# Modulated block mixing mLSTM, causal convolution and sparse attention branches

A Trainium2 kernel in Tile, and a series of changes to it. Each change is traced through the code, then its result is given.

The kernel normalises 256 tokens of width 1024, modulates them from a conditioning vector, runs three branches (mLSTM "a", convolution "b", sparse attention "c"), mixes them through gates and projects the result onto a residual. Most weights arrive by DMA into `raw` tiles and are split into an F32R part and its remainder, so that a product is three matmuls accumulated in PSUM. The PSUM banks form three rings, `mm` (3), `sd` (3) and `ml` (2). Python generators stand for side tasks: `Loom` models engine times and ring slots to decide in which order instructions are written, and `need` forces a task to its end. Tile adds the waits between engines and gives each tile its slot at its first write.

## The inputs

The reference program's inputs, by name, type and shape:

~~~text
x: float32 [1, 256, 1024]
c: float32 [1, 1024]
w_ada: float32 [1, 1024, 3072]
b_ada: float32 [1, 3072]
norm_pre: float32 [1, 1024]
norm_post: float32 [1, 1024]
w_in: float32 [1, 1024, 14880]
b_in: float32 [1, 14880]
mlstm_conv_w: float32 [1, 4, 2048]
mlstm_conv_b: float32 [1, 2048]
mlstm_norm: float32 [1, 1024]
conf_dw_w: float32 [1, 31, 1024]
conf_dw_b: float32 [1, 1024]
conf_ln_g: float32 [1, 1024]
conf_ln_b: float32 [1, 1024]
nsa_cmp_pe: float32 [1, 2, 32, 128]
nsa_cmp_w1: float32 [1, 2, 4096, 256]
nsa_cmp_w2: float32 [1, 2, 256, 128]
w_branch: float32 [1, 3, 1024, 1024]
w_out: float32 [1, 1024, 1024]
~~~

## The kernel

This version passes the check below. Parts that the changes do not touch are left out, as marked.

~~~python
import collections
from contextlib import ExitStack
import numpy as np
import concourse.bass as bass
import concourse.tile as tile
from concourse import mybir
from concourse._compat import with_exitstack
from concourse.masks import make_identity
F32 = mybir.dt.float32
F32R = mybir.dt.float32r
AF = mybir.ActivationFunctionType
OP = mybir.AluOpType
AX = mybir.AxisListType
S = 256
D = 1024
KT = D // 128
H_A = 4
H_C = 8
CONF_K = 31
QK_CONV = 4
N_ADA = 3 * D
SIZES = dict(aq=1024, ak=1024, av=1024, ao=1024, az=1024, ai=4, af=4, ba=1024, bb=1024, bz=1024,
             cq=1024, ckc=256, cvc=256, cks=256, cvs=256, ckw=256, cvw=256, cg=24, cz=1024, mg=3072)
OFF = {}
# ... lines 25 to 28 left out
N_IN = _o
VROW = ("av", "cv", "az", "ao", "mg")
COLS = dict(av=("av",), cv=("cvs", "cvw"), az=("az",), ao=("ao",), mg=("mg",))
ORDER = [(n, 0) for n in ("ckc", "cvc", "cks", "ckw")] + [("cv", 0), ("cv", 1)] + [("cq", i) for i in range(4)]
# ... lines 33 to 40 left out
GROUP = {ng: i for i, ng in enumerate(ORDER)}
AI, AFG, CG, N_MISC = 0, 4, 8, 32
VB_MG = 1024 + 512 + N_MISC
VB_AZ = VB_MG + 3 * D
VB_AO = VB_AZ + D
PAR = {}
_c = 0
for _n, _s in (("c", 8), ("b_ada", 24), ("npre", 8), ("b_ba", 8), ("b_bb", 8), ("npost", 8),
               ("b_in", 2 * len(ORDER)), ("qkw", QK_CONV * 16), ("qkb", 16), ("anorm", 8), ("cw", CONF_K * 8), ("cb", 8),
               ("lng", 8), ("lnb", 8), ("pe", 64), ("w2", 512)):
    PAR[_n] = _c
    _c += _s
NPAR = _c
NEARLY = 56
CATCH = 7
BRANCHES = ((2, "c"), (0, "a"), (1, "b"))
AHEAD = {2: ((0, 1), ()), 0: ((0,), (1,)), 1: ((0, 1), ())}
HEAT = (10, 0)
LEAD = 2
BANKS = dict(mm=3, sd=3, ml=2)
BIG, MID = 10, 3
RAWS, HIS, LOS = 4, 3, 3
GAP = 600.0
SLACK = 250.0
BACKLOG = 1500.0
ROOM = dict(act=900.0, dve=900.0)
class Loom:
    HOP = {"pe": 250.0, "act": 130.0, "dve": 150.0, "dma": 0.0}
    OWN = {"pe": 0.0, "act": 140.0, "dve": 125.0, "dma": 0.0}
    def __init__(self, pin):
# ... lines 71 to 77 left out
        self.table = None
        self.window, self.busy, self.cold = 0, 0.0, False
        self.tasks = []
        self.fill = []
        self.forcing = 0
        self.run = False
    def alloc(self, tile, tag, bufs):
        ring = self.rings.setdefault(tag, dict(free=[0.0] * bufs, live=collections.deque()))
        if not ring["free"]:
            old = ring["live"].popleft()
            ring["free"].append(self.last.get(old, 0.0))
        self.floor[tile.tensor.name] = min(ring["free"])
        ring["free"].remove(min(ring["free"]))
        ring["live"].append(tile.tensor.name)
        return tile
    def drop(self, *tiles):
        for t in tiles:
            for ring in self.rings.values():
                if t.tensor.name in ring["live"]:
                    ring["live"].remove(t.tensor.name)
                    ring["free"].append(self.last.get(t.tensor.name, 0.0))
    def slot(self, tag, n=1):
        while tag in self.rings and len(self.rings[tag]["free"]) < n and not self.forcing:
            yield self.now() + 300
        if tag in self.rings and len(self.rings[tag]["free"]) >= n:
            yield sorted(self.rings[tag]["free"])[n - 1] + self.HOP["pe"]
    @staticmethod
    def span(ap):
        return ap.offset, ap.offset + sum(n_ * abs(s_) - abs(s_) for s_, n_ in list(ap.ap)[1:]) + 1
# ... lines 107 to 116 left out
    def until(self, engine, *aps):
        return max(self.when(engine, a) for a in aps) + (SLACK if engine == "pe" else 0.0)
# ... lines 119 to 147 left out
    def width(a):
        return int(np.prod(a.shape[1:]))
# ... lines 150 to 178 left out
    def load(self, queue, dst, src):
        self.pin(queue.dma_start(dst, src))
        bytes_ = 128 * 4 * self.width(dst) if dst.shape[0] == 128 else 0
        start = max(self.free["dma"], self.floor.get(dst.tensor.name, 0.0) + 1270)
        self.free["dma"] = end = self.done("dma", start, bytes_ / 400, [dst], [])
        self.due[dst.tensor.name][self.span(dst)] = (end + 900, "dma")
    def room(self, engine):
        return self.free[engine] - ROOM[engine]
    def now(self):
        return self.free["pe"]
    def weave(self):
        while True:
            full = self.free["dve"] > self.now() + BACKLOG
            task = next((t for t in self.tasks if t[0] <= self.now() and not (full and t[3] == 3)), None)
            if task is None:
                break
            self.step(task)
        while self.fill and self.free["dve"] < self.now() + GAP:
            self.step(self.fill[0])
            if self.fill[0][2]:
                self.fill.pop(0)
    def step(self, task):
        try:
            task[0] = next(task[1])
        except StopIteration:
            task[2] = True
            if task in self.tasks:
                self.tasks.remove(task)
    def spawn(self, gen, rank=2):
        task = [0.0, gen, False, rank]
        i = next((i for i, t in enumerate(self.tasks) if t[3] > rank or (t[3] == rank == 1)), len(self.tasks))
        self.tasks.insert(i, task)
        return task
    def need(self, task):
        self.forcing += 1
        while not task[2]:
            self.step(task)
        self.forcing -= 1
    def calm(self, engine, ap):
        yield self.until(engine, ap)
        while self.run and not self.forcing:
            yield self.now() + 300
    def after(self, *tasks):
        for t in tasks:
            while not t[2]:
                if self.forcing:
                    self.need(t)
                else:
                    yield self.now() + 300
class Line:
    def __init__(self, loom, engine, name):
        self.loom, self.engine, self.name = loom, engine, name
    def __getattr__(self, op):
        fn = getattr(self.engine, op)
        return lambda *args, **kw: self.loom.issue(self.name, op, fn, args, kw)
@with_exitstack
def trunk(ctx: ExitStack, tc, xtok, wada, wave0, wgrp, wmisc, w1, wbr, wout, par, vbias, out):
    nc = tc.nc
    const = ctx.enter_context(tc.tile_pool(name="const", bufs=1))
    mid = ctx.enter_context(tc.tile_pool(name="mid", bufs=MID))
    vrow = ctx.enter_context(tc.tile_pool(name="vrow", bufs=2))
    raws = ctx.enter_context(tc.tile_pool(name="raws", bufs=RAWS))
    his = ctx.enter_context(tc.tile_pool(name="his", bufs=HIS))
    los = ctx.enter_context(tc.tile_pool(name="los", bufs=LOS))
    big = ctx.enter_context(tc.tile_pool(name="big", bufs=BIG))
    work = ctx.enter_context(tc.tile_pool(name="work", bufs=2))
    dram = ctx.enter_context(tc.tile_pool(name="dram", bufs=1, space=bass.MemoryType.DRAM))
    psum = ctx.enter_context(tc.tile_pool(name="psum", bufs=4, space=bass.MemoryType.PSUM))
    loom = Loom(tc.keep_in_program_order)
    act, dve, pe = [Line(loom, e, n) for e, n in ((nc.scalar, "act"), (nc.vector, "dve"), (nc.tensor, "pe"))]
    pool = nc.gpsimd
    until, weave, spawn, need, drop = loom.until, loom.weave, loom.spawn, loom.need, loom.drop
    def bigt(name, dt=F32, shape=None):
        return big.tile(shape or [128, KT, S], dt, name=name, tag="big")
    def midt(name, shape):
        return mid.tile(shape, F32, name=name, tag="mid")
    def vbt(name):
        return vrow.tile([128, D], F32, name=name, tag="vb")
    def bank(name, kind="mm"):
        return loom.alloc(psum.tile([128, 512], F32, name=name, tag=kind, bufs=BANKS[kind]), kind, BANKS[kind])
    def ringt(pool_, shape, name, tag, bufs, dt=F32):
        return loom.alloc(pool_.tile(shape, dt, name=name, tag=tag, bufs=bufs), tag, bufs)
    def rawt(shape, name):
        return ringt(raws, shape, name, "raw", RAWS)
    def mm(o, l, r, start, stop, **kw):
        return pe.matmul(o, l, r, start=start, stop=stop, **kw)
    def flip(o, a):
        return pe.transpose(o, a, ident)
    ones = const.tile([128, 128], F32, name="ones")
    pool.memset(ones, 1.0)
    eps = const.tile([128, 1], F32, name="eps")
    pool.memset(eps, 1e-6)
    warm = const.tile([128, 1], F32, name="warm")
    def heat(n):
        ps = bank("ps_heat")
        for _ in range(n):
            mm(ps[:, 0:128], ones, ones, True, True)
        drop(ps)
    x_sb = bigt("x_sb", shape=[128, 2, D])
    p_sb = const.tile([128, NPAR], F32, name="p_sb")
    loom.load(nc.scalar, p_sb[:, 0:NEARLY], par[:, 0:NEARLY])
    for t in range(2):
        loom.load(nc.sync, x_sb[:, t], xtok[:, D * t:D * t + D])
    heat(HEAT[0])
    act.activation(warm, ones[:, 0:1], AF.Sqrt)
    def pc(name, i=0, n=1):
        return p_sb[:, PAR[name] + i:PAR[name] + i + n]
    ident = const.tile([128, 128], F32, name="ident")
    make_identity(nc, ident)
    cb = const.tile([128, D], F32, name="cb")
    def causal(o, rows_ge_cols, fill):
        pool.affine_select(out=o, in_=o, compare_op=OP.is_ge, fill=fill, base=0,
                           pattern=[[-1, 128]] if rows_ge_cols else [[1, 128]],
                           channel_multiplier=1 if rows_ge_cols else -1)
    upper = const.tile([128, 128], F32, name="upper")
    pool.memset(upper, 1.0)
    causal(upper, False, 0.0)
    m_dec = const.tile([128, S], F32, name="m_dec")
    pool.memset(m_dec, 0.0)
    causal(m_dec[:, 0:128], False, 1e30)
    msk0 = const.tile([128, 272], F32, name="msk0")
    msk1 = const.tile([128, 528], F32, name="msk1")
    pool.memset(msk0, 0.0)
    pool.memset(msk1, 0.0)
    for m in (msk0[:, 0:128], msk0[:, 128:256], msk1[:, 0:128], msk1[:, 400:528]):
        causal(m, True, -1e30)
    keep = const.tile([128, 2, 16], F32, name="keep")
    pool.memset(keep, 1.0)
    for m, b, f in ((msk0[:, 256:272], 0, -1e30), (msk1[:, 384:400], 1, -1e30),
                    (keep[:, 0], 0, 0.0), (keep[:, 1], 1, 0.0)):
        pool.affine_select(out=m, in_=m, compare_op=OP.is_ge, fill=f, base=128 * b - 31,
                           pattern=[[-16, 16]], channel_multiplier=1)
    def split(raw, hi, lo):
        yield until("act", raw)
        act.copy(hi, raw)
        yield until("dve", hi)
        dve.tensor_tensor(lo, raw, hi, op=OP.subtract)
    order = []
    vb_a = {}
    def load_vb_a(n):
        vb_a[n] = vbt("vb_" + n)
        at = VB_AZ if n == "az" else VB_AO
        loom.load(nc.sync, vb_a[n], vbias[:, at:at + D].broadcast_to([128, D]))
    for n, i in ORDER:
        if n in ("az", "ao") and i == 0:
            order.append(lambda n=n: load_vb_a(n))
        if n != "mg":
            order.append(("wgrp", (GROUP[n, i],), 2, 1))
    vb_mg = {}
    def load_vb(b):
        vb_mg[b] = vbt("vb_mg")
        loom.load(nc.sync, vb_mg[b], vbias[:, VB_MG + D * b:VB_MG + D * b + D].broadcast_to([128, D]))
    for b, _ in BRANCHES:
        order.append(lambda b=b: load_vb(b))
# ... lines 333 to 336 left out
    vb_kv = const.tile([128, 512 + N_MISC], F32, name="vb_kv")
    wm = work.tile([128, KT * N_MISC], F32, name="wm", tag="mv_")
# ... lines 339 to 369 left out
        def work_():
            yield from split(raw, hi, lo)
            if last:
                drop(raw)
                held[0] -= 1
                prefetch()
        ready.append((key, hi, lo, spawn(work_(), 0)))
    def part(name, *i):
        while (loads or halves) and len(ready) < 1 + LEAD:
            stage()
        key, hi, lo, task = ready.popleft()
        assert key == (name,) + i, (key, name, i)
        need(task)
        return hi, lo
    def rsqrt(v, r, t):
        dve.reciprocal(r, v)
        act.activation(r, r, AF.Sqrt)
        yield until("dve", r)
        dve.tensor_tensor(t, r, v, op=OP.mult)
        dve.scalar_tensor_tensor(t, t, -0.5, r, op0=OP.mult, op1=OP.mult)
        dve.scalar_tensor_tensor(r, t, 1.5, r, op0=OP.add, op1=OP.mult)
    def at_once(gen):
        for _ in gen:
            pass
    xn = bigt("xn")
    xnf = xn.rearrange("p k s -> p (k s)")
    ss, r, v = [work.tile([128, 2], F32, name=f"x{n}", bufs=1) for n in "srv"]
    rrow = const.tile([128, S], F32, name="rrow")
    def evac_late(i):
        act.mul(xn[:, 2 * i:2 * i + 2], ptr[i].rearrange("p (k s) -> p k s", k=2), -0.5)
        drop(ptr[i])
    def evac_x(i, j):
        dve.tensor_tensor(xn[:, 2 * i + j], ptr[i][:, S * j:S * j + S], rrow, op=OP.mult)
        if j:
            drop(ptr[i])
    ptr = [bank("ps_x", "ml")]
    ps_cb = [bank("ps_cb", "sd") for _ in range(2)]
    def flip_x(k, t):
        flip(ptr[k // 2][:, 256 * (k % 2) + 128 * t:256 * (k % 2) + 128 * t + 128], x_sb[:, t, 128 * k:128 * k + 128])
# ... lines 409 to 431 left out
    adac = const.tile([128, 24], F32, name="adac")
    def ada_dot(row, j):
        return dve.scalar_tensor_tensor(row, row, 1.0, cb, op0=OP.mult, op1=OP.mult, accum_out=adac[:, j:j + 1])
# ... lines 435 to 437 left out
    acol = const.tile([128, 8], F32, name="acol")
    bcol = const.tile([128, 8], F32, name="bcol")
# ... lines 440 to 462 left out
            def scale_mm(js):
                for j in js:
                    mm(ps_a[:, 0:128], raw[:, 0, 128 * j:128 * j + 128], pc("c", j).broadcast_to([128, 128]),
                       j == 0, j == KT - 1)
# ... lines 467 to 521 left out
        def w0(f, j, w, x, start, stop):
            c = (f % 4) * 256 + j * 128
            mm(banks[f][:, j * S:(j + 1) * S], w[f // 4][:, c:c + 128], x[:, k], start, stop, skip_group_check=True)
# ... lines 525 to 533 left out
    gather4 = const.tile([128, 32], F32, name="gather4")
# ... lines 535 to 553 left out
    for i in range(3):
        a = gather4 if i else ident[:, 0:32]
        dve.tensor_tensor(gather4, a, ident[:, 32 * i + 32:32 * i + 64], op=OP.add)
    def feat(o, hi, lo, x_hi, x_lo):
        for k in range(KT):
            w = hi[:, k * 128:k * 128 + 128]
# ... lines 560 to 567 left out
    def group_feat(name, i, evac):
        g = GROUP[name, i]
        for j in range(2):
            hi, lo = part("wgrp", g)
            ps = bank("ps_f")
            feat(ps[:, 0:S], hi, lo, h_hi, h_lo)
            evac(2 * i + j, ps[:, 0:S], pc("b_in", 2 * g + j))
# ... lines 575 to 591 left out
    def group_tok(name, c, evac):
        tok(lambda i: ("wgrp", GROUP[name, 2 * c + i]), h_hi, h_lo, evac)
    def evac_fn(dst, fn=AF.Identity):
        def f(t, ps, b):
            act.activation(dst(t), ps, fn, bias=b)
        return f
# ... lines 598 to 612 left out
    def conv_gen():
        for f in range(0, 8, 2):
            if f == 2:
                need(g_u)
            yield from dwconv([u[:, f], u[:, f + 1]], lambda e: u[:, f + e, 1:], CONF_K,
                              lambda j, e: pc("cw", j * 8 + f + e), lambda e: pc("cb", f + e), "acc")
    def fold(a):
        dve.tensor_tensor(a[:, 0:2], a[:, 0:2], a[:, 2:4], op=OP.add)
        dve.tensor_tensor(a[:, 0], a[:, 0], a[:, 1], op=OP.add)
    def lnorm_gen():
# ... lines 623 to 649 left out
        v, r, n = [work.tile([128, 2], F32, name=f"rc{i}", bufs=1) for i in range(3)]
# ... lines 651 to 667 left out
    def conf_tail(y_hi, y_lo):
        for h in range(2):
            yield until("act", u[:, 4 * h + 3, 1:])
            for k in range(4 * h, 4 * h + 4):
                act.activation(u[:, k, 1:], u[:, k, 1:], AF.Silu, bias=pc("lnb", k), scale=pc("lng", k))
            for k in range(4 * h, 4 * h + 4, 2):
                yield until("dve", u[:, k + 1, 1:])
                dve.tensor_tensor(zb[:, k:k + 2], zb[:, k:k + 2], u[:, k:k + 2, 1:], op=OP.mult)
                yield from ysplit(zb, y_hi, y_lo, k)
    def ysplit(y, y_hi, y_lo, k):
        yield until("act", y[:, k:k + 2])
        act.copy(y_hi[:, k:k + 2], y[:, k:k + 2])
        yield until("dve", y_hi[:, k:k + 2])
        dve.tensor_tensor(y_lo[:, k:k + 2], y[:, k:k + 2], y_hi[:, k:k + 2], op=OP.subtract)
    def raw_slot():
        held[1] += 1
        while held[0] + held[1] > RAWS:
            yield loom.now() + 300
    def raw_free(raw):
        drop(raw)
        held[1] -= 1
        prefetch()
    def gate_gen():
        for k in range(0, 8, 2):
            yield from raw_slot()
            raw = rawt([128, 2, D], "a_raw2")
            loom.load(nc.sync, raw, wada[8 + k // 2])
            yield until("dve", raw)
            for i in range(2):
                ada_dot(raw[:, i], 16 + k + i)
                yield loom.now() + 1500
            raw_free(raw)
        gp = const.tile([128, 8], F32, name="gp")
        dve.tensor_tensor(gp, adac[:, 16:24], pc("b_ada", 16, 8), op=OP.add)
        dve.scalar_tensor_tensor(gp, gp, -0.5, pc("npost", 0, 8), op0=OP.mult, op1=OP.mult)
        yield until("pe", gp)
        yield from loom.slot("sd")
        ps = bank("ps_g", "sd")
        flip(ps[0:8, 0:128], gp)
        grow = const.tile([8, 128], F32, name="grow")
        yield until("act", ps)
        act.copy(grow, ps[0:8, 0:128])
        drop(ps)
        scratch = dram.tile([8, 128], F32, name="scratch")
        loom.load(nc.sync, scratch, grow)
        loom.load(nc.sync, gprow, scratch.rearrange("k p -> (k p)")[None, :].broadcast_to([128, D]))
    ckb = bigt("ckb", shape=[128, 2, 1024])
    ckv = ckb[:, 0].rearrange("p (a b c) -> p a b c", a=2, b=2)
    kk = [const.tile([128, 528], F32, name=f"kk{g}") for g in range(2)]
    vtok = midt("vtok", [128, 2, 2, 256])
    vcmp = [const.tile([128, 128], F32R, name=f"vcmp{g}") for g in range(2)]
    for g in range(2):
        pool.memset(vcmp[g].bitcast(F32), 0.0)
    def cmp_gen(j):
# ... lines 722 to 728 left out
        def load(c):
            w = rawt([128, 8, 256], "w1_raw")
            loom.load(nc.sync, w, w1[4 * j + c])
            return w
# ... lines 733 to 745 left out
        yield until("act", ps)
        act.copy(part, ps[:, 0:256])
        drop(ps)
        yield until("pe", part)
        yield from loom.slot("sd")
        ps = bank("ps_c2", "sd")
        for f in range(2):
            mm(ps[:, 32 * f:32 * f + 32], part[:, 128 * f:128 * f + 128], gather4, True, True)
        hid = work.tile([128, 64], F32, name="hid", tag="hid")
        yield until("act", ps)
        act.copy(hid, ps[:, 0:64])
        drop(ps)
        yield until("dve", hid)
        t = work.tile([128, 64], F32, name="gt", tag="gt")
# ... lines 760 to 762 left out
        yield until("act", t)
        act.activation(t, t, AF.Tanh, scale=0.7978845608028654)
        yield until("dve", t)
        dve.tensor_scalar(t, t, 0.5, 0.5, op0=OP.mult, op1=OP.add)
        dve.tensor_tensor(hid, hid, t, op=OP.mult)
        yield until("pe", hid)
        w2 = [pc("w2", (2 * j + f) * 128, 128) for f in range(2)]
        if j == 0:
            yield from loom.slot("sd")
            ps = bank("ps_kc", "sd")
            for f in range(2):
                mm(ps[:, 0:32], w2[f], hid[:, 32 * f:32 * f + 32], f == 0, f == 1)
            yield until("act", ps)
            for g in range(2):
                act.copy(kk[g][:, 384:400], ps[:, 16 * g:16 * g + 16])
            drop(ps)
        else:
            for g in range(2):
                yield from loom.slot("sd")
                ps = bank("ps_vc", "sd")
                for f in range(2):
                    mm(ps[0:16, 0:128], hid[:, 32 * f + 16 * g:32 * f + 16 * g + 16], w2[f], f == 0, f == 1)
                yield until("act", ps)
                for q in (0, 32):
                    act.copy(vcmp[g][q:q + 16, :], ps[0:16, 0:128])
                yield until("dve", vcmp[g])
                dve.tensor_tensor(vcmp[g][64:80, :], ps[0:16, 0:128], vcmp[g][0:16, :], op=OP.subtract)
                drop(ps)
    blk = ckb[:, 1].rearrange("p (a b) -> p a b", a=32)
    pool.memset(blk, 0.0)
    def cmp_both():
        yield from cmp_gen(1)
        yield from cmp_gen(0)
    tokm = const.tile([128, 2, N_MISC], F32, name="tokm")
    gsig = const.tile([128, 2, 24], F32, name="gsig")
    acols = const.tile([128, 2, 4], F32, name="acols")
    thr = const.tile([128, 2, 4], F32, name="thr")
    mrow = const.tile([128, S], F32, name="mrow")
    pool.memset(mrow, 0.0)
    mspread = midt("mspread", [128, 4 * S])
    def misc_gen():
        yield until("pe", wm)
        yield from loom.slot("ml")
        ps = bank("ps_m", "ml")
        for k in range(KT):
            q = k % 4
            mm(ps[32 * q:32 * q + 32, 0:S], wm[:, N_MISC * k:N_MISC * k + N_MISC], h_f[:, k], k < 4, k >= 4,
               tile_position=(0, 32 * q), skip_group_check=True)
        parts_ = ringt(work, [128, S], "parts_", "mu", 1)
        yield until("act", ps)
        act.copy(parts_, ps[:, 0:S])
        drop(ps)
        yield until("pe", parts_)
        yield from loom.slot("ml")
        ps = bank("ps_m", "ml")
        for t in range(2):
            mm(ps[:, N_MISC * t:N_MISC * t + N_MISC], parts_[:, 128 * t:128 * t + 128], gather4, True, True)
        yield until("dve", ps)
        dve.tensor_tensor(tokm, ps[:, 0:2 * N_MISC].rearrange("p (t n) -> p t n", t=2),
                          vb_kv[:, None, 512:].broadcast_to([128, 2, N_MISC]), op=OP.add)
        drop(ps)
        yield until("act", tokm)
# ... lines 825 to 828 left out
        def small(name):
            return work.tile([128, 2, 4], F32, name=name, tag=name, bufs=1)
# ... lines 831 to 877 left out
        scratch = dram.tile([4, S], F32, name="mscr")
# ... lines 879 to 892 left out
    SC = 128.0 ** -0.5
    def nsa_gen(qs, oc, ptc):
        for g in range(2):
            for t in range(2):
                pm = bigt("pm", shape=[128, 4, 528])
                mx = work.tile([128, 3, 4], F32, name="mx", tag="mx")
                def two(ap):
                    w = ap[:, 256:384]
                    return bass.AP(tensor=w.tensor, offset=w.offset, ap=[list(w.ap[0]), [144, 2], [1, 128]])
                def segments(ap):
                    if t == 0:
                        return [ap[:, 256:272], ap[:, 0:128], ap[:, 128:256]]
                    return [ap[:, 384:400], ap[:, 0:256], two(ap)]
# ... lines 906 to 921 left out
                for j in range(4):
# ... lines 923 to 927 left out
                    for i in (1, 2, 0):
                        segs[i].append(dst[i])
                        yield max(until("dve", src[i]), loom.room("dve"))
                        dve.tensor_tensor_reduce(dst[i], src[i], msk[i], scale=1.0, scalar=-1e30, op0=OP.add,
                                                 op1=OP.max, accum_out=mx[:, i, j:j + 1])
                    drop(*src)
                    if t == 1 and j < 3:
                        yield from loom.slot("sd", 2)
                        srcs.append(score(j + 1))
                dve.tensor_scalar(mx, mx, -SC, None, op0=OP.mult)
                sm = work.tile([128, 3, 4], F32, name="sm", tag="sm")
                yield until("act", mx)
                loom.run = True
                for j in range(4):
                    for i in range(3):
                        yield loom.room("act")
                        act.activation(segs[i][j], segs[i][j], AF.Exp, bias=mx[:, i, j:j + 1], scale=SC,
                                       accum_out=sm[:, i, j:j + 1])
                pc_ = pm[:, :, 256:272] if t == 0 else pm[:, :, 384:400]
                loom.run = False
                yield until("dve", sm, pm)
                dve.tensor_tensor(pc_, pc_, keep[:, t, None, :].broadcast_to([128, 4, 16]), op=OP.mult)
                dve.tensor_reduce(sm[:, 0], pc_, axis=AX.X, op=OP.add)
                dve.tensor_scalar(sm, sm, 1e-30, None, op0=OP.max)
# ... lines 952 to 956 left out
                    w = pm[:, :, 256:384]
                    w = bass.AP(tensor=w.tensor, offset=w.offset,
                                ap=[list(w.ap[0]), list(w.ap[1]), [144, 2], [1, 128]])
                    full = [pc_, pm[:, :, 0:256], w]
                for i in range(3):
                    z = sm[:, i, :, None] if len(full[i].shape) == 3 else sm[:, i, :, None, None]
                    dve.tensor_tensor(full[i], full[i], z.broadcast_to(list(full[i].shape)), op=OP.mult)
                    yield loom.room("dve")
                yield until("pe", pm)
                if t == 0:
                    blocks = [(0, 0, 0), (128, 1, 0), (256, 2, 0)]
                else:
                    blocks = [(128, 0, 0), (0, 0, 1), (256, 1, 0), (400, 1, 1), (384, 2, 0)]
                def flips(c, kind, kt):
                    w = 16 if kind == 2 else 128
                    yield from loom.slot("sd")
                    pt = bank("ps_p", "sd")
                    for j in range(4):
                        flip(pt[0:w, 128 * j:128 * j + 128], pm[:, j, c:c + w])
                    yield until("act", pt)
                    if kind == 2:
                        for q in (0, 64):
                            act.copy(ptc[q:q + 16, :], pt[0:16, :])
                        yield until("dve", ptc)
                        dve.tensor_tensor(ptc[32:48, :], pt[0:16, :], ptc[0:16, :], op=OP.subtract)
                        drop(pt)
                        return vcmp[g], ptc
                    p_t = ringt(work, [128, 512], "p_t", "p_t", 2)
                    act.copy(p_t, pt)
                    drop(pt)
                    return vtok[:, kt, kind, 128 * g:128 * g + 128], p_t
                last = yield from flips(*blocks.pop())
                ops = yield from flips(*blocks[0])
                for b in range(len(blocks) + 1):
                    v, p_t = ops
                    if b + 1 < len(blocks):
                        ops = yield from flips(*blocks[b + 1])
                    else:
                        ops = last
                    yield until("pe", p_t)
                    if b == 0:
                        yield from loom.slot("sd")
                        po = bank("ps_o", "sd")
                    mm(po, v, p_t, b == 0, b == len(blocks))
                yield until("act", po)
                act.copy(oc[:, 4 * g:4 * g + 4, 128 * t:128 * t + 128], po.rearrange("p (j q) -> p j q", j=4))
                drop(po)
    def qk_gen(pre, dst, e0, *deps):
        yield from loom.after(*deps)
        yield until("act", pre)
        yield from dwconv([pre[:, 0], pre[:, 1]], lambda e: dst[:, e], QK_CONV,
                          lambda j, e: pc("qkw", 16 * j + e0 + e), lambda e: pc("qkb", e0 + e), "qacc")
        drop(pre)
        yield from loom.calm("act", dst)
        act.activation(dst, dst, AF.Silu)
    st = work.tile([128, 4, 2, 6], F32, name="st", tag="st", bufs=1)
    mv = work.tile([128, 4, 2, 2], F32, name="mv", tag="mv", bufs=1)
    dab = work.tile([128, 4, 2], F32, name="dab", tag="dab", bufs=1)
    def weigh_gen(h, mq, mk, w, *deps):
        yield from loom.after(*deps)
        yield until("pe", mq, mk)
        yield from loom.slot("ml")
        ps = bank("ps_qk", "ml")
        for i in range(2):
            mm(ps[:, 0:256], mk[:, i, 0:128], mq[:, i], i == 0, i == 1)
# ... lines 1022 to 1050 left out
    def hnorm_gen(num, ga):
        f = work.tile([128, 4, 2], F32, name="hf_", tag="hf_", bufs=1)
        v2 = work.tile([128, 4, 2], F32, name="hv_", tag="hv_", bufs=1)
# ... lines 1054 to 1058 left out
        v3 = work.tile([128, 4, 2], F32, name="hw_", tag="hw_", bufs=1)
        v4 = work.tile([128, 4, 2], F32, name="hx_", tag="hx_", bufs=1)
        yield from rsqrt(v2, v3, v4)
        dve.tensor_tensor(f, f, v3, op=OP.mult)
        nb = work.tile([128, 4, 2], F32, name="hb_", tag="hb_", bufs=1)
# ... lines 1064 to 1094 left out
    def evac_kk(slc):
        o = (128, 0) if slc else (256, 400)
        def f(t, ps, b):
            for i in range(2):
                act.activation(kk[t][:, o[i]:o[i] + 128], ps[:, 128 * i:128 * i + 128], AF.Identity, bias=b)
        return f
# ... lines 1101 to 1108 left out
    ptc = const.tile([128, 512], F32R, name="ptc")
    pool.memset(ptc.bitcast(F32), 0.0)
    def nsa_all():
        yield from loom.after(g_cmp, g_misc)
        yield until("pe", *kk)
        yield from nsa_gen(qs, oc, ptc)
    g_nsa = spawn(nsa_all())
    g_head, g_w = [], []
    def silu_gen(h, *deps):
        yield from loom.after(*deps)
        for z in [zb[:, 2 * h:2 * h + 2]] + ([ga[:, t, 256 * h - 256:256 * h + 256] for t in range(2)] if h % 2 else []):
            if h < 3:
                yield from loom.calm("act", z)
            act.activation(z, z, AF.Silu)
# ... lines 1123 to 1126 left out
    for h in range(4):
        qk = work.tile([128, 4, S], F32, name="qk")
# ... lines 1129 to 1136 left out
        w = work.tile([128, 384], F32, name="wt", tag="wt", bufs=1)
        g_w.append(spawn(weigh_gen(h, qk[:, 0:2], qk[:, 2:4], w, *deps), 1))
        if h % 2 == 0:
            v2 = work.tile([128, 2, 2, 257], F32, name="mv_")
            pool.memset(v2[:, :, :, 256:257], 1.0)
            def evac_av(t, ps):
                dve.tensor_tensor(v2[:, :, t, 0:256], ps.rearrange("p (a b) -> p a b", a=2),
                                  vb_av[:, 256 * h:256 * h + 512].rearrange("p (a b) -> p a b", a=2), op=OP.add)
# ... lines 1145 to 1147 left out
            def evac_az(t, ps):
                w_ = slice(256 * h - 256, 256 * h + 256)
                dve.tensor_tensor(ga[:, t, w_], ps, vb_a["az"][:, w_], op=OP.add)
# ... lines 1151 to 1155 left out
    def gated(s, y, *deps):
        yield from loom.after(*deps)
        yield until("dve", s)
        dve.tensor_tensor(y, y, s, op=OP.mult)
        drop(s)
    late_ = []
    def evac_cz(t, ps, b):
        if len(late_) > 1:
            need(late_[-2])
        s = ringt(work, [128, S], "sz", "t256", 2)
        act.activation(s, ps, AF.Silu, bias=b)
        late_.append(spawn(gated(s, oc[:, t]), 1))
    def ao_gate(s, y):
        yield until("act", s)
        act.activation(s, s, AF.Sigmoid)
        yield from gated(s, y, *g_silu)
    for c in range(2):
        sao = midt("sao", [128, 2, 512])
        def evac_ao(t, ps):
            w_ = slice(512 * c, 512 * c + 512)
            dve.tensor_tensor(sao[:, t], ps, vb_a["ao"][:, w_], op=OP.add)
            late_.append(spawn(ao_gate(sao[:, t], ga[:, t, w_]), 1))
        group_tok("ao", c, evac_ao)
    need(g_nsa)
    yc_hi, yc_lo = bigt("yc_hi", F32R), bigt("yc_lo", F32R)
    def split_c():
        for k in range(0, KT, 2):
            while len(late_) < 6 + k:
                yield loom.now() + 300
            yield from loom.after(*late_[4 + k:6 + k])
            yield from ysplit(oc, yc_hi, yc_lo, k)
    g_c = spawn(split_c(), 1)
    for i in range(4):
        group_feat("cz", i, evac_cz)
    gprow = midt("gprow", [128, D])
    need(g_head[-1])
    for t in late_:
        need(t)
    ysides = {}
    def branch_a():
        yield from hnorm_gen(num, ga)
        y_hi, y_lo = bigt("ya_hi", F32R), bigt("ya_lo", F32R)
        ysides["a"] = y_hi, y_lo
        yield from hsplit_gen(num, y_hi, y_lo)
    c_done = [0.0, None, False]
    def branch_b():
        yield from loom.after(g_conv)
        yield from lnorm_gen()
        yield from loom.after(c_done)
        y_hi, y_lo = bigt("yb_hi", F32R), bigt("yb_lo", F32R)
        ysides["b"] = y_hi, y_lo
        yield from conf_tail(y_hi, y_lo)
    def gate_late():
        yield from loom.after(g_b)
        yield from gate_gen()
    g_a, g_b = spawn(branch_a(), 3), spawn(branch_b(), 3)
    g_gate = spawn(gate_late(), 3)
    ysides["c"] = yc_hi, yc_lo
    before = {2: [g_c], 0: [g_a], 1: [g_conv, g_b]}
    merged = bigt("merged", shape=[128, 2, D])
    gates, g_sig, lasts = {}, {}, []
    def sig(g):
        yield until("act", g)
        act.activation(g, g, AF.Sigmoid)
    def mix_gate(b, c):
        gs = loom.alloc(work.tile([128, 2, 512], F32, name="gs", tag="qk"), "gs", 2)
        gates[b, c] = gs
        def evac(t, ps):
            dve.tensor_tensor(gs[:, t], ps, vb_mg[b][:, 512 * c:512 * c + 512], op=OP.add)
            g_sig[b, c, t] = spawn(sig(gs[:, t]), 1)
        group_tok("mg", 2 * b + c, evac)
    def msplit(c):
        for f in range(4 * c, 4 * c + 4, 2):
            yield until("pe", *[merged[:, t, 128 * f:128 * f + 256] for t in range(2)])
            yield from loom.slot("sd")
            pt = bank("ps_mf", "sd")
            for i in range(2):
                for t in range(2):
                    flip(pt[:, 256 * i + 128 * t:256 * i + 128 * t + 128], merged[:, t, 128 * (f + i):128 * (f + i) + 128])
            q = pt.rearrange("p (a b) -> p a b", a=2)
            yield until("act", pt)
            act.copy(m_hi[:, f:f + 2], q)
            yield until("dve", m_hi[:, f:f + 2])
            dve.tensor_tensor(m_lo[:, f:f + 2], q, m_hi[:, f:f + 2], op=OP.subtract)
            drop(pt)
    for st_, (i, n) in enumerate(BRANCHES):
        for c in range(2):
            for q in AHEAD[i][c]:
# ... lines 1244 to 1246 left out
            if st_ == 2 and c == 0:
                m_hi, m_lo = bigt("m_hi", F32R), bigt("m_lo", F32R)
            gs = gates[i, c]
            def evac_br(t, ps):
# ... lines 1251 to 1256 left out
                    dve.tensor_tensor(m, m, gs[:, t], op=OP.add)
            tok(lambda q: ("wbr", i, 2 * c + q), *ysides[n], evac_br)
            drop(gs)
            if st_ == 2:
                lasts.append(spawn(msplit(c), 1))
        c_done[2] = True
    need(g_gate)
    xt = bigt("xt")
    loom.load(nc.sync, xt.rearrange("p a b -> p (a b)"), xtok)
    po = [[bank(f"ps_out{t}{c}", "ml" if t else "sd") for c in range(2)] for t in range(2)]
    parts = []
    def out_mm(t, c, f):
        hi, lo = parts[f]
        ts = slice(128 * t, 128 * t + 128)
        w = slice(512 * c, 512 * c + 512)
        mm(po[t][c], m_hi[:, f, ts], hi[:, w], f == 0, False)
        mm(po[t][c], m_hi[:, f, ts], lo[:, w], False, False)
        mm(po[t][c], m_lo[:, f, ts], hi[:, w], False, f == KT - 1)
    tail = KT - 3
    for f in range(KT):
        parts.append(part("wout", f // 2))
        if f % 4 == 0:
            need(lasts[f // 4])
        if f < tail:
            for t in range(2):
                for c in range(2):
                    out_mm(t, c, f)
                    weave()
    act.activation(warm, warm, AF.Sqrt)
    xt = xt.rearrange("p a b -> p (a b)")
    rs, res = [], []
    def weigh(t, c):
        dve.tensor_tensor(res[t][:, c], po[t][c], gprow[:, 512 * c:512 * c + 512], op=OP.mult)
    def finish(t, c, n=1):
        m = 512 // n
        for i in range(n):
            o = res[t][:, c, m * i:m * i + m]
            at = 512 * c + m * i
            dve.scalar_tensor_tensor(o, o, rs[t], xt[:, D * t + at:D * t + at + m], op0=OP.mult, op1=OP.add)
            nc.sync.dma_start(out[128 * t:128 * t + 128, at:at + m], o)
    for t in range(2):
        for fs in (range(tail, KT - 1), range(KT - 1, KT)) if t == 0 else (range(tail, KT),):
            for c in range(2):
                for f in fs:
                    out_mm(t, c, f)
        r, v, n = [work.tile([128, 1], F32, name=f"o{x}", tag=f"o{x}") for x in "rvn"]
        ss = [work.tile([128, 1], F32, name=f"ss{c}", tag=f"ss{c}") for c in range(2)]
        rs.append(r)
        res.append(midt("res", [128, 2, 512]))
        for c in range(2):
            scr = work.tile([128, 512], F32, name="sqo", tag="p_t")
            act.activation(scr, po[t][c], AF.Square, accum_out=ss[c])
        weigh(t, 0)
        dve.tensor_scalar(ss[0], ss[0], 1.0 / D, 1e-6, op0=OP.mult, op1=OP.add)
        if t == 0:
            weigh(t, 1)
        else:
            finish(0, 1)
        act.activation(r, ss[1], AF.Sqrt, bias=ss[0], scale=1.0 / D)
        act.activation(v, ss[1], AF.Identity, bias=ss[0], scale=1.0 / D)
        if t == 1:
            weigh(t, 1)
        dve.reciprocal(r, r)
        dve.tensor_scalar(n, v, r, r, op0=OP.mult, op1=OP.mult)
        dve.scalar_tensor_tensor(r, n, -3.0, r, op0=OP.add, op1=OP.mult)
        finish(t, 0)
    finish(1, 1, 2)
def pack(x, c, w_ada, b_ada, norm_pre, norm_post, w_in, b_in, mlstm_conv_w, mlstm_conv_b, mlstm_norm, conf_dw_w,
         conf_dw_b, conf_ln_g, conf_ln_b, nsa_cmp_pe, nsa_cmp_w1, nsa_cmp_w2, w_branch, w_out):
    def arr(a):
        return np.asarray(a)
    def cc(a):
        return np.ascontiguousarray(a)
    x = arr(x)[0]
    w_in, b_in = arr(w_in)[0], arr(b_in)[0]
    def ktiles(w):
        k, n = w.shape
        return w.reshape(k // 128, 128, n).transpose(1, 0, 2).reshape(128, -1)
    def cols(v):
        return v.reshape(-1, 128).T
    a = {}
    a["xtok"] = cc(x.reshape(2, 128, D).transpose(1, 0, 2).reshape(128, 2 * D))
    wa = arr(w_ada)[0].T.reshape(3, 8, 128, D)
    pairs = [np.stack([wa[1, k], wa[0, k]], 1) for k in range(8)]
    pairs[0] = np.stack([ktiles(wa[1, 0].T), wa[0, 0]], 1)
    pairs += [np.stack([wa[2, k], wa[2, k + 1]], 1) for k in range(0, 8, 2)]
    a["wada"] = cc(np.stack(pairs))
    o = OFF["ba"], OFF["bb"]
    w0 = np.stack([w_in[:, o[0]:o[0] + 1024].reshape(D, 8, 128), w_in[:, o[1]:o[1] + 1024].reshape(D, 8, 128)], 2)
    a["wave0"] = cc(w0.reshape(8, 128, 2048))
    def group(n, i):
        if n in VROW:
            w = np.concatenate([w_in[:, OFF[m]:OFF[m] + SIZES[m]] for m in COLS[n]], 1)
            return ktiles(w[512 * (i % 2):512 * (i % 2) + 512, 512 * (i // 2):512 * (i // 2) + 512])
        w = ktiles(w_in[:, OFF[n] + 256 * i:OFF[n] + 256 * i + 256])
        return w.reshape(128, 8, 2, 128).transpose(0, 2, 1, 3).reshape(128, 2048)
    a["wgrp"] = cc(np.stack([group(n, i) for n, i in ORDER]))
    wm = np.zeros((D, N_MISC), w_in.dtype)
    bm = np.zeros((N_MISC,), b_in.dtype)
    for at, n in ((AI, "ai"), (AFG, "af"), (CG, "cg")):
        wm[:, at:at + SIZES[n]] = w_in[:, OFF[n]:OFF[n] + SIZES[n]]
        bm[at:at + SIZES[n]] = b_in[OFF[n]:OFF[n] + SIZES[n]]
    a["wmisc"] = cc(ktiles(wm))
    w1 = arr(nsa_cmp_w1)[0].reshape(2, 4, 8, 128, 256).transpose(0, 1, 3, 2, 4)
    a["w1"] = cc(w1.reshape(8, 128, 8, 256))
# ... lines 1362 to 1364 left out
    a["wout"] = cc(wo.reshape(4, 128, 2 * D))
    p = np.zeros((128, NPAR), b_in.dtype)
    def put(name, v):
        p[:, PAR[name]:PAR[name] + v.shape[1]] = v
# ... lines 1369 to 1371 left out
    put("npost", cols(arr(norm_post)[0]))
    put("b_in", np.concatenate([cols(b_in[OFF[n] + 256 * i:OFF[n] + 256 * i + 256]) if n not in VROW
                                else np.zeros((128, 2), b_in.dtype) for n, i in ORDER], 1))
    put("b_ba", cols(b_in[OFF["ba"]:OFF["ba"] + 1024]))
    put("b_bb", cols(b_in[OFF["bb"]:OFF["bb"] + 1024]))
# ... lines 1377 to 1379 left out
    put("cw", cols(arr(conf_dw_w)[0].reshape(-1)))
    put("cb", cols(arr(conf_dw_b)[0]))
    put("lng", cols(arr(conf_ln_g)[0]))
    put("lnb", cols(arr(conf_ln_b)[0]))
# ... lines 1384 to 1390 left out
def kernel(**inputs):
# ... lines 1392 to 1395 left out
    args = [nc.dram_tensor(f"in_{n}_dram", a.shape, mybir.dt.from_np(a.dtype), kind="ExternalInput").ap()
            for n, a in arrays.items()]
    args.append(nc.dram_tensor("out_0_dram", (S, D), F32, kind="ExternalOutput").ap())
# ... lines 1399 to 1403 left out
~~~

## The check

Each version is built for the chip and then run in the instruction-level simulator with its race detector on. The run must end, and the outputs must be finite and agree with the reference within bounds. A version can fail by a data race (a PSUM bank conflict among them), a semaphore race, a deadlock, NaN or inf, wrong values, a read of memory that it has not written, or a refusal by the build. The simulator fills memory that was never written with NaN and refuses most reads of bytes that still belong to an earlier tile. Tile gives a tile its slot at its first write; tiles of one tag take their slots in the order in which the code first writes them, while other ready work may be reordered; a deadlock over slots is found when the kernel is built.

## Change 1, to the kernel above

~~~diff
--- before.py
+++ after.py
@@ -1205,11 +1205,7 @@
         y_hi, y_lo = bigt("yb_hi", F32R), bigt("yb_lo", F32R)
         ysides["b"] = y_hi, y_lo
         yield from conf_tail(y_hi, y_lo)
-    def gate_late():
-        yield from loom.after(g_b)
-        yield from gate_gen()
-    g_a, g_b = spawn(branch_a(), 3), spawn(branch_b(), 3)
-    g_gate = spawn(gate_late(), 3)
+    g_a, g_b, g_gate = spawn(branch_a(), 3), spawn(branch_b(), 3), spawn(gate_gen(), 3)
     ysides["c"] = yc_hi, yc_lo
     before = {2: [g_c], 0: [g_a], 1: [g_conv, g_b]}
     merged = bigt("merged", shape=[128, 2, D])
@@ -1338,7 +1334,6 @@
     a["xtok"] = cc(x.reshape(2, 128, D).transpose(1, 0, 2).reshape(128, 2 * D))
     wa = arr(w_ada)[0].T.reshape(3, 8, 128, D)
     pairs = [np.stack([wa[1, k], wa[0, k]], 1) for k in range(8)]
-    pairs[0] = np.stack([ktiles(wa[1, 0].T), wa[0, 0]], 1)
     pairs += [np.stack([wa[2, k], wa[2, k + 1]], 1) for k in range(0, 8, 2)]
     a["wada"] = cc(np.stack(pairs))
     o = OFF["ba"], OFF["bb"]
~~~

The change starts `gate_gen` beside `branch_a` and `branch_b` instead of after `g_b`, and packs the first `wada` block like the other seven of its kind, without `ktiles`. Two things are to be checked: whether the layout of the first `wada` block matches what every reader of it, `scale_mm` included, indexes, and whether `gate_gen` can get its `raw` and `sd` slots and write `gprow` while both branches are unfinished.

`wa[1, 0][m, d]` is the weight from conditioning channel `d` to feature `m`. `scale_mm` takes `raw[:, 0, 128 * j:128 * j + 128]` as the stationary operand and `pc("c", j)` as the moving one. The Trainium skill's TensorE page gives a matmul as `lhsT.T @ rhs`, so row m of `ps_a` sums `raw[p, 0, 128j+m]` times c[128j+p] over p and the eight j. `ktiles(wa[1, 0].T)` put `wa[1, 0][m, 128j+p]` at that index. The plain block puts `wa[1, 0][p, 128j+m]` there, so each of the eight 128 by 128 pieces enters transposed. A row layout suits `ada_dot`, which multiplies a row by `cb`, but not `scale_mm`.

`gate_gen` reads `wada[8 + k // 2]`, blocks 8 to 11, whose packing is untouched. It holds one `raw` tile at a time, freed by `raw_free`, and one `sd` bank, dropped after the copy to `grow`. `need(g_gate)` still precedes every `weigh` that reads `gprow`.

The start of `gate_gen` is harmless. The 128 sums in `ps_a` are finite but belong to a transposed weight, so the outputs are wrong.

Verdict: it gives wrong values.

Result: the version gave wrong values.

~~~text
output 0 (1, 256, 1024): relative error 3.397e-01 (under 2e-2 is asked for); farthest at (0, 223, 782): 26.0716552734375 for -6.638303279876709
~~~

## Change 2, to the kernel above

~~~diff
--- before.py
+++ after.py
@@ -1263,15 +1263,18 @@
     need(g_gate)
     xt = bigt("xt")
     loom.load(nc.sync, xt.rearrange("p a b -> p (a b)"), xtok)
-    po = [[bank(f"ps_out{t}{c}", "ml" if t else "sd") for c in range(2)] for t in range(2)]
+    CUTS = [[(0, 512), (512, 1024)], [(0, 512), (512, 768), (768, 1024)]]
+    po = [[bank(f"ps_out{t}{c}", "mm" if c > 1 else "ml" if t else "sd") for c in range(len(CUTS[t]))] for t in range(2)]
     parts = []
     def out_mm(t, c, f):
         hi, lo = parts[f]
         ts = slice(128 * t, 128 * t + 128)
-        w = slice(512 * c, 512 * c + 512)
-        mm(po[t][c], m_hi[:, f, ts], hi[:, w], f == 0, False)
-        mm(po[t][c], m_hi[:, f, ts], lo[:, w], False, False)
-        mm(po[t][c], m_lo[:, f, ts], hi[:, w], False, f == KT - 1)
+        c0, c1 = CUTS[t][c]
+        w = slice(c0, c1)
+        o = po[t][c][:, 0:c1 - c0]
+        mm(o, m_hi[:, f, ts], hi[:, w], f == 0, False)
+        mm(o, m_hi[:, f, ts], lo[:, w], False, False)
+        mm(o, m_lo[:, f, ts], hi[:, w], False, f == KT - 1)
     tail = KT - 3
     for f in range(KT):
         parts.append(part("wout", f // 2))
@@ -1279,48 +1282,55 @@
             need(lasts[f // 4])
         if f < tail:
             for t in range(2):
-                for c in range(2):
+                for c in range(len(CUTS[t])):
                     out_mm(t, c, f)
                     weave()
     act.activation(warm, warm, AF.Sqrt)
     xt = xt.rearrange("p a b -> p (a b)")
     rs, res = [], []
     def weigh(t, c):
-        dve.tensor_tensor(res[t][:, c], po[t][c], gprow[:, 512 * c:512 * c + 512], op=OP.mult)
-    def finish(t, c, n=1):
-        m = 512 // n
-        for i in range(n):
-            o = res[t][:, c, m * i:m * i + m]
-            at = 512 * c + m * i
-            dve.scalar_tensor_tensor(o, o, rs[t], xt[:, D * t + at:D * t + at + m], op0=OP.mult, op1=OP.add)
-            nc.sync.dma_start(out[128 * t:128 * t + 128, at:at + m], o)
+        c0, c1 = CUTS[t][c]
+        dve.tensor_tensor(res[t][:, c0:c1], po[t][c][:, 0:c1 - c0], gprow[:, c0:c1], op=OP.mult)
+    def finish(t, c0, c1, aside=False):
+        o, x_ = res[t][:, c0:c1], xt[:, D * t + c0:D * t + c1]
+        if aside:
+            act.mul(o, o, rs[t])
+            pool.tensor_tensor(o, o, x_, op=OP.add)
+        else:
+            dve.scalar_tensor_tensor(o, o, rs[t], x_, op0=OP.mult, op1=OP.add)
+        nc.sync.dma_start(out[128 * t:128 * t + 128, c0:c1], o)
     for t in range(2):
         for fs in (range(tail, KT - 1), range(KT - 1, KT)) if t == 0 else (range(tail, KT),):
-            for c in range(2):
+            for c in range(len(CUTS[t])):
                 for f in fs:
                     out_mm(t, c, f)
         r, v, n = [work.tile([128, 1], F32, name=f"o{x}", tag=f"o{x}") for x in "rvn"]
-        ss = [work.tile([128, 1], F32, name=f"ss{c}", tag=f"ss{c}") for c in range(2)]
+        ss = [work.tile([128, 1], F32, name=f"ss{c}", tag=f"ss{c}") for c in range(2 + t)]
         rs.append(r)
-        res.append(midt("res", [128, 2, 512]))
-        for c in range(2):
+        res.append(midt("res", [128, D]))
+        for c, (c0, c1) in enumerate(CUTS[t]):
             scr = work.tile([128, 512], F32, name="sqo", tag="p_t")
-            act.activation(scr, po[t][c], AF.Square, accum_out=ss[c])
+            act.activation(scr[:, 0:c1 - c0], po[t][c][:, 0:c1 - c0], AF.Square, accum_out=ss[c])
         weigh(t, 0)
         dve.tensor_scalar(ss[0], ss[0], 1.0 / D, 1e-6, op0=OP.mult, op1=OP.add)
         if t == 0:
             weigh(t, 1)
         else:
-            finish(0, 1)
-        act.activation(r, ss[1], AF.Sqrt, bias=ss[0], scale=1.0 / D)
-        act.activation(v, ss[1], AF.Identity, bias=ss[0], scale=1.0 / D)
+            finish(0, 512, 1024)
+            weigh(t, 1)
+            dve.scalar_tensor_tensor(ss[0], ss[1], 1.0 / D, ss[0], op0=OP.mult, op1=OP.add)
+        act.activation(r, ss[-1], AF.Sqrt, bias=ss[0], scale=1.0 / D)
+        act.activation(v, ss[-1], AF.Identity, bias=ss[0], scale=1.0 / D)
         if t == 1:
-            weigh(t, 1)
+            weigh(t, 2)
         dve.reciprocal(r, r)
         dve.tensor_scalar(n, v, r, r, op0=OP.mult, op1=OP.mult)
         dve.scalar_tensor_tensor(r, n, -3.0, r, op0=OP.add, op1=OP.mult)
-        finish(t, 0)
-    finish(1, 1, 2)
+        if t == 0:
+            finish(t, 0, 512)
+    finish(1, 0, 256, True)
+    for c in range(256, D, 256):
+        finish(1, c, c + 256)
 def pack(x, c, w_ada, b_ada, norm_pre, norm_post, w_in, b_in, mlstm_conv_w, mlstm_conv_b, mlstm_norm, conf_dw_w,
          conf_dw_b, conf_ln_g, conf_ln_b, nsa_cmp_pe, nsa_cmp_w1, nsa_cmp_w2, w_branch, w_out):
     def arr(a):
~~~

The change cuts the second token half's output into three column ranges, with a third accumulator in an `mm` bank, and finishes its columns in quarters, one on `act` and `pool`. Two things are to be checked: whether the `mm` bank stays its accumulator's own from first matmul to last read, and whether the three `ss` sums and the `weigh` and `finish` ranges cover each column once, in dependency order.

`po[1][2]` is one of three `mm` banks, first written by `out_mm(1, 2, 0)`, since the `f < tail` loop runs `range(len(CUTS[t]))`, three cuts for `t = 1`. With `tail` 5 that loop covers f 0 to 4 and `range(tail, KT)` covers 5 to 7: 24 matmuls on columns 0:256, starting at `f == 0` and stopping at `f == KT - 1`. The Square pass and `weigh(1, 2)` read only those columns. Accumulators such as `ps_f` go to `evac` in their own turn, ahead of this write, and `msplit`, woven between, takes `sd`. Those earlier reads do not depend on this accumulator, so Tile can hand the bank over, and it is kept until `weigh(1, 2)`.

For `t = 1`, `ss[0]` is scaled with 1e-6 added, gains `ss[1]` over D, and `ss[-1]` enters in the Sqrt and Identity calls: 512, 256 and 256 columns. All three `weigh` calls precede `finish(1, ...)`, which takes four quarters after the last write of `r`. Half 0 gets 0:512, then 512:1024. In the `aside` quarter `act.mul`, the `pool` add and the DMA each read the previous one's SBUF output, so Tile orders them.

Verdict: it passes the check.

Result: the version passed the check.

## Change 3, on top of change 2

~~~diff
--- before.py
+++ after.py
@@ -783,10 +783,7 @@
                 for f in range(2):
                     mm(ps[0:16, 0:128], hid[:, 32 * f + 16 * g:32 * f + 16 * g + 16], w2[f], f == 0, f == 1)
                 yield until("act", ps)
-                for q in (0, 32):
-                    act.copy(vcmp[g][q:q + 16, :], ps[0:16, 0:128])
-                yield until("dve", vcmp[g])
-                dve.tensor_tensor(vcmp[g][64:80, :], ps[0:16, 0:128], vcmp[g][0:16, :], op=OP.subtract)
+                act.copy(vcmp[g][0:16, :], ps[0:16, 0:128])
                 drop(ps)
     blk = ckb[:, 1].rearrange("p (a b) -> p a b", a=32)
     pool.memset(blk, 0.0)
@@ -963,6 +960,8 @@
                     dve.tensor_tensor(full[i], full[i], z.broadcast_to(list(full[i].shape)), op=OP.mult)
                     yield loom.room("dve")
                 yield until("pe", pm)
+                yield from loom.slot("sd", 2)
+                po = bank("ps_o", "sd")
                 if t == 0:
                     blocks = [(0, 0, 0), (128, 1, 0), (256, 2, 0)]
                 else:
~~~

The change fills only rows 0 to 15 of each `vcmp` with one copy, and takes a `ps_o` bank before `flips` after waiting for two `sd` slots. Two things are to be checked: whether the product of `vcmp` with the three filled stripes of `ptc` stays within bounds, and whether the `sd` ring's account of taken and dropped `ps_o` banks lets each later `slot` wait end.

Each `vcmp[g]` is zeroed by `pool.memset(vcmp[g].bitcast(F32), 0.0)`, and the single copy then fills rows 0 to 15. In `ptc`, rows 0 to 15 and 64 to 79 hold rounded weights and rows 32 to 47 their remainder, all finite. The last two stripes now meet zero rows of `vcmp` and add nothing. Rounded weights times rounded values remain in full. The missing products each carry one F32R remainder, the low-order part lost in rounding, so the compressed term loses precision only.

`if b == 0:` still takes its own `ps_o`, and `drop(po)` returns that one alone, so the early one stays in `live`. It is never written and occupies no PSUM slot in Tile. By turn two of four, two stranded names plus the written `ps_o` make three, and `flips` waits until `need(g_nsa)` raises `forcing`; `alloc` then reclaims the oldest name. In the last turn `ps_o` and `ps_p` are live together, which leaves one stranded entry of three. Two remain for the single-bank waits of `gate_gen` and `msplit`; once `po` takes both, `need(lasts[f // 4])` ends an `msplit` wait in the same way, and `alloc` reclaims the stranded name.

Verdict: it passes the check.

Result: the version passed the check.
